# A change to a kernel

A Trainium2 kernel in raw Bass. Each change is traced through the code before it is run; then its result is given, and at the end why.

## The inputs

From the reference program:

~~~python
D_MODEL = 1024
BATCH = 1
SEQ = 1024
DEPTH = 1
DEC_BATCH = 8
DEC_SEQ = 8
PAST_LEN = 2048
PAGE_SIZE = 128
N_HEADS = 8
N_KV_HEADS = 2
REP = N_HEADS // N_KV_HEADS
HEAD_DIM = 64
ATTN_WIDTH = N_HEADS * HEAD_DIM
KV_WIDTH = N_KV_HEADS * HEAD_DIM
WINDOW = 128
ATTN_BLOCK = WINDOW
ROT_DIM = HEAD_DIM // 4
ROPE_THETA = 500000.0
NEG_INF = -1e30
SSM_WIDTH = D_MODEL - ATTN_WIDTH
SSM_GROUP = 16
N_SSM_GROUPS = SSM_WIDTH // SSM_GROUP
SSM_STATE = 64
IN_WIDTH = ATTN_WIDTH + 2 * KV_WIDTH + SSM_WIDTH
PEER_HEADS = 8
N_KEYS = 128
N_EXPERTS = N_KEYS * N_KEYS
PEER_TOPK = 16
PEER_QDIM = 256
PEER_HALF = PEER_QDIM // 2
PEER_CHUNK = 128
RMS_EPS = 1e-5
kernel_name = 'hymba_swa_s5_peer_step'
~~~

The reference program's inputs, by name, type and shape:

~~~text
x_prompt: float32 [1, 1024, 1024]
x_sample: float32 [8, 8, 1024]
cache_k: float32 [1, 8, 128, 2, 64]
cache_v: float32 [1, 8, 128, 2, 64]
state_ssm_re: float32 [1, 8, 32, 64]
state_ssm_im: float32 [1, 8, 32, 64]
norm_mix: float32 [1, 1024]
w_in: float32 [1, 1024, 1280]
b_in: float32 [1, 1280]
attn_sinks: float32 [1, 8]
ssm_lam_re: float32 [1, 32, 64]
ssm_lam_im: float32 [1, 32, 64]
ssm_log_step: float32 [1, 32]
ssm_b_re: float32 [1, 32, 64, 16]
ssm_b_im: float32 [1, 32, 64, 16]
ssm_c_re: float32 [1, 32, 16, 64]
ssm_c_im: float32 [1, 32, 16, 64]
ssm_d: float32 [1, 512]
ssm_w_glu: float32 [1, 512, 512]
ssm_b_glu: float32 [1, 512]
norm_attn_out: float32 [1, 512]
norm_ssm_out: float32 [1, 512]
w_out: float32 [1, 1024, 1024]
norm_ffn: float32 [1, 1024]
peer_w_query: float32 [1, 1024, 2048]
peer_sub_keys: float32 [1, 8, 2, 128, 128]
peer_u: float32 [1, 16384, 1024]
peer_v: float32 [1, 16384, 1024]
norm_final: float32 [1024]
~~~

## The kernel

This version passes the check below. Parts that the changes do not touch are left out, as marked.

~~~python
from contextlib import ExitStack
import concourse.bass as bass
import numpy as np
from concourse import mybir
F32 = mybir.dt.float32
U32 = mybir.dt.uint32
ALU = mybir.AluOpType
ACT = mybir.ActivationFunctionType
AX = mybir.AxisListType
P = 128
D = 1024
KD = D // P
SEQ, NB, DEC = 1024, 8, 8
NS_ROWS = NB * DEC
PT = SEQ // P
ROWS_PAD = (PT + 1) * P
assert 2 * NS_ROWS == P
PAST = 2048
HEADS, KV, REP, HD = 8, 2, 4, 64
AW = HEADS * HD
W = 128
ROT = HD // 4
HALF = ROT // 2
SW = D - AW
# ... lines 25 to 30 left out
IN_W = AW + 2 * KV * HD + SW
U_COL = AW + 2 * KV * HD
# ... lines 33 to 35 left out
SCALE = HD ** -0.5
# ... lines 37 to 41 left out
class Count:
    def __init__(self, sem, step=1):
        self.sem, self.step = sem, step
        self.first = 2 if step == 1 else 1
    def prime(self, eng):
        assert self.step == 1
        eng.sem_inc(self.sem, 1)
    def mark(self, ins):
        ins.then_inc(self.sem, 16 if self.step >= 16 else 1)
    def of(self, eng, t):
        if isinstance(t, int) and t + self.first <= 0:
            return
        eng.wait_ge(self.sem, (t + self.first) * self.step)
    def held(self, eng, t):
        self.of(eng, t)
        eng.nop(nofuse=True)
class Steps:
    def __init__(self, sem):
        self.sem, self.n = sem, 0
    def mark(self, ins):
        self.n += 1
        ins.then_inc(self.sem, 1)
        return self.n
    def chain(self, eng, ins):
        self.mark(ins)
        eng.wait_ge(self.sem, self.n)
class Core:
    def __init__(self, nc, ctx, sems):
        self.nc, self.ctx, self.sems = nc, ctx, sems
    def sb(self, name, shape, dt=F32):
        return self.ctx.enter_context(self.nc.sbuf_tensor(name, shape, dt))
    def ps(self, name, shape):
        return self.ctx.enter_context(self.nc.psum_tensor(name, shape, F32))
    def sem(self, name):
        self.sems.append(self.nc.alloc_semaphore(name=name))
        return self.sems[-1]
    def count(self, name, step=1):
        return Count(self.sem(name), step)
    def steps(self, name):
        return Steps(self.sem(name))
def bcast(ap, n, dim):
    shape = list(ap.shape)
    return ap.unsqueeze(dim).to_broadcast(shape[:dim] + [n] + shape[dim:])
def mix_tokens(nc, sems, a, s, shared):
    with ExitStack() as ctx:
        c = Core(nc, ctx, sems)
        w_in = c.sb("w_in", [P, KD, IN_W])
        w_top, g_attn, ident, half = shared.w_top, shared.g_attn, shared.ident, shared.half
        b_in = c.sb("b_in", [P, IN_W])
# ... lines 91 to 96 stand in the diff
        xT = c.sb("xT", [P, KD, P])
        pj = c.sb("pj", [P, 2, IN_W])
        rt = c.sb("rt", [P, 4, HEADS + KV, HALF])
        qT = c.sb("qT", [P, REP, P])
        kT = c.sb("kT", [P, 2, P])
        vb = c.sb("vb", [P, 2, P])
        sc = c.sb("sc", [P, HEADS, 2 * W])
        pr = c.sb("pr", [P, HEADS, 2 * W])
        ptr = c.sb("ptr", [P, 2 * HEADS, P])
        at = c.sb("at", [P, AW])
        at2 = c.sb("at2", [P, AW])
        aT = c.sb("aT", [P, AW // P, P])
        small = c.sb("small_a", [P, 8, HEADS])
        stat = c.sb("stat_a", [P, 8])
        mx, nm, sd, es, rs, den, rden = (small[:, i, :] for i in range(7))
        ssx, msx, rsx, ssa, msa, rsa = (stat[:, i:i + 1] for i in range(6))
        PJ = c.ps("PJ", [P, 3, 512])
        SC = c.ps("SC", [P, 4, 2, 2 * W])
# ... lines 115 to 124 stand in the diff
                 "qkT_done scored maxed shifted probs_done p_turned ptr_act ptr_dve weighed at_done "
# ... lines 126 to 170 stand in the diff
                    k[n].prime(pool)
                def rstd(t, src, ms, out, width, ready, mid, done):
                    ready.held(pool, t)
# ... lines 174 to 184 stand in the diff
                    pool.tensor_tensor(rt[:, 1], x2, sin, ALU.mult)
                    pool.tensor_tensor(rt[:, 2], x2, cos, ALU.mult)
                    k["rope_mul"].mark(pool.tensor_tensor(rt[:, 3], x1, sin, ALU.mult))
# ... lines 188 to 222 stand in the diff
                    for h in range(HEADS):
# ... lines 224 to 247 stand in the diff
                        ins = nc.vector.tensor_tensor(
# ... lines 249 to 283 stand in the diff
                    k["at_done"].mark(nc.vector.tensor_tensor(
                        at[:].rearrange("p (h d) -> p h d", d=HD), X[:].rearrange("p (h d) -> p h d", d=HD),
                        bcast(rden, HD, 2), ALU.mult))
                    k["at_done"].of(dve, t)
# ... lines 288 to 328 stand in the diff
                    for r in range(REP):
# ... lines 330 to 335 stand in the diff
                        ins = nc.tensor.matmul(SC[:, h // 2, h % 2, :], qT[g * HD:(g + 1) * HD, r, :],
# ... lines 337 to 342 stand in the diff
                    for h in range(HEADS):
                        for w in range(2):
                            n = 2 * h + w
                            ins = nc.tensor.transpose(SCf[:, n * P:(n + 1) * P], pr[:, h, w * W:(w + 1) * W], ident[:])
                    k["p_turned"].mark(ins)
                    k["ptr_act"].of(pe, t)
                    k["ptr_dve"].of(pe, t)
                    k["v_kept"].of(pe, t)
                    k["aT_done"].of(pe, t - 1)
                    for h in range(HEADS):
                        g = h // REP
                        for w in range(2):
# ... lines 355 to 376 stand in the diff
    def __getitem__(self, name):
        if name not in self.sems:
            self.sems[name] = self.core.sem(f"{self.phase}_{name}")
        return self.sems[name]
def mix_samples(nc, sems, a, s, shared):
    with ExitStack() as ctx:
        c = Core(nc, ctx, sems)
        w_top, g_attn, ident, half = shared.w_top, shared.g_attn, shared.ident, shared.half
        R, NK = NS_ROWS, W + DEC
        qkv = c.sb("qkv_s", [R, U_COL])
        xr = c.sb("xr_s", [R, D])
# ... lines 388 to 390 left out
        mask = c.sb("mask_s", [P, NK])
        sink = c.sb("sink_s", [P, KV])
        qT = c.sb("qT_s", [P, NB, REP, DEC])
        kT = c.sb("kT_s", [P, NB, NK])
        sc = c.sb("sc_s", [P, 4, NK])
# ... lines 396 to 401 left out
        at = c.sb("at_s", [R, AW])
        at2 = c.sb("at2_s", [R, AW])
        aT = c.sb("aT_s", [P, AW // P, R])
        mx, nm, sd, es, rs, den, rden = (small[:, i, :] for i in range(7))
        ss, ms, rstd = (stat[0:R, i:i + 1] for i in range(3))
# ... lines 407 to 411 left out
        loads, qkv_in, back_in, stores = c.sem("loads_s"), c.sem("qkv_in"), c.sem("back_in"), c.sem("stores_s")
        with nc.Block() as block:
            @block.sync
            def _(sp):
                sp.dma_start(qkv[:], s["pj"]).then_inc(qkv_in, 16)
                sp.dma_start(kc[:], a["cache_k"].rearrange("b j n -> j b n")).then_inc(loads, 16)
                sp.dma_start(vc[:], a["cache_v"].rearrange("b j n -> j b n")).then_inc(loads, 16)
# ... lines 419 to 425 stand in the diff
                    sp.dma_start(out[:, W - DEC:W, :], s["pj"][:, lo:lo + KV * HD].rearrange("(b i) n -> b i n", i=DEC)).then_inc(stores, 16)
                sp.wait_ge(ev["o_done"], 1)
                sp.dma_start(s["attn_s"], oS[:].rearrange("p n d -> p (n d)")).then_inc(ev["o_out"], 16)
                sp.wait_ge(ev["o_out"], 16)
# ... lines 430 to 434 left out
                sp.wait_ge(ev["x1"], 1)
                for lo in (SEQ, SEQ + R):
                    sp.dma_start(s["x1"][lo:lo + R, :], xr[:]).then_inc(stores, 16)
                sp.wait_ge(stores, 16 * 6)
            @block.gpsimd
            def _(pool):
                pool.wait_ge(ev["ss"], 1)
                pool.tensor_scalar(ms, ss, 1.0 / AW, EPS, ALU.mult, ALU.add).then_inc(ev["ms"], 1)
                pool.wait_ge(ev["ms"], 1)
                pool.tensor_tensor(rstd, ms, half[0:R, :], ALU.pow).then_inc(ev["rstd"], 1)
            @block.scalar
            def _(act):
# ... lines 447 to 450 left out
                act.wait_ge(ev["shifted"], 1)
                for n in range(4):
                    nc.scalar.activation(pr[:, n, :], sc[:, n, :], ACT.Exp, bias=nm[:, n:n + 1], accum_out=rs[:, n:n + 1])
                nc.scalar.activation(es, sd, ACT.Exp).then_inc(ev["probs"], 1)
                act.wait_ge(ev["p_turned"], 1)
# ... lines 456 to 460 left out
            def _(dve):
                dve.wait_ge(ev["k_turned"], 1)
                nc.vector.tensor_copy(kT[:, :, 0:W], KB[:]).then_inc(ev["kT"], 1)
                dve.wait_ge(loads, 16 * 6)
                dve.wait_ge(ev["scored"], 1)
# ... lines 466 to 471 left out
                ins.then_inc(ev["maxed"], 1)
                dve.wait_ge(ev["maxed"], 1)
                nc.vector.tensor_scalar(nm, mx, -1.0, None, ALU.mult)
                nc.vector.tensor_tensor(sd.rearrange("p (g f) -> p g f", g=KV), bcast(sink[:], 2, 2),
                                        mx.rearrange("p (g f) -> p g f", g=KV), ALU.subtract).then_inc(ev["shifted"], 1)
                dve.wait_ge(ev["probs"], 1)
                nc.vector.tensor_tensor(den, rs, es, ALU.add).then_inc(ev["den"], 1)
                dve.wait_ge(ev["den"], 1)
                nc.vector.reciprocal(rden, den).then_inc(ev["rden"], 1)
                dve.wait_ge(ev["rden"], 1)
                dve.wait_ge(ev["weighed"], 1)
                nc.vector.tensor_tensor(oS[:], PO[:, 0, 0:4 * HD].rearrange("p (n d) -> p n d", d=HD),
                                        bcast(rden, HD, 2), ALU.mult).then_inc(ev["o_done"], 1)
                dve.wait_ge(back_in, 16 * NB * KV)
                nc.vector.tensor_tensor_reduce(at2[:], at[:], at[:], 1.0, 0.0, ALU.mult, ALU.add, ss).then_inc(ev["ss"], 1)
                dve.wait_ge(ev["ss"], 1)
                dve.wait_ge(ev["rstd"], 1)
                nc.vector.tensor_scalar(at2[:], at[:], rstd, None, ALU.mult).then_inc(ev["at2"], 1)
                dve.wait_ge(ev["a_turned"], 1)
                nc.vector.tensor_tensor(aT[:], TR[:, 0:4 * R].rearrange("p (k n) -> p k n", n=R), bcast(g_attn[:], R, 2),
                                        ALU.mult).then_inc(ev["aT"], 1)
                dve.wait_ge(ev["mixed"], 1)
# ... lines 494 to 496 left out
                ins.then_inc(ev["x1"], 1)
            @block.tensor
            def _(pe):
# ... lines 500 to 503 left out
                pe.wait_ge(loads, 16 * 6)
# ... lines 505 to 515 left out
                ins.then_inc(ev["scored"], 1)
# ... lines 517 to 521 left out
                ins.then_inc(ev["p_turned"], 1)
# ... lines 523 to 531 left out
                ins.then_inc(ev["weighed"], 1)
                pe.wait_ge(ev["at2"], 1)
                for j in range(AW // P):
                    ins = nc.tensor.transpose(TR[:, j * R:(j + 1) * R], at2[:, j * P:(j + 1) * P], ident[0:R, 0:R])
                ins.then_inc(ev["a_turned"], 1)
                pe.wait_ge(ev["aT"], 1)
# ... lines 538 to 541 left out
                ins.then_inc(ev["mixed"], 1)
class Shared:
    def __init__(self, c):
        self.w_top = c.sb("w_top", [P, AW // P, D])
        self.g_attn = c.sb("g_attn", [P, AW // P])
        self.ident = c.sb("ident", [P, P])
        self.half = c.sb("minus_half", [P, 1])
def run_ssm(nc, sems, a, s):
    with ExitStack() as ctx:
        c = Core(nc, ctx, sems)
        ident = c.sb("ident_c", [P, P])
# ... lines 553 to 583 left out
        loads, u_in, us_in, toe, stores = (c.sem(n) for n in ("loads_m", "u_in", "us_in", "toe_in", "stores_m"))
        copied = c.sem("bu_copied")
        y_copied = c.sem("y_copied")
        def tell(eng, name):
            eng.sem_inc(ev[name], 1)
        def mul(eng, st, dst, x, y, t1, t2, part, neg=False):
# ... lines 590 to 609 left out
        with nc.Block() as block:
            @block.sync
            def _(sp):
                sp.dma_start(lstep[:], a["log_step"]).then_inc(loads, 16)
                for x, part in enumerate(("re", "im")):
                    sp.dma_start(lam[x][:], a[f"lam_{part}"]).then_inc(loads, 16)
                    sp.dma_start(Bm[x][:], a[f"b_{part}"]).then_inc(loads, 16)
                    sp.dma_start(Cm[x][:], a[f"c_{part}"]).then_inc(loads, 16)
                    sp.dma_start(h0[x][:], a[f"h0_{part}"]).then_inc(loads, 16)
                sp.dma_start(dsk[:].rearrange("p g c -> p (g c)"), a["d_skip"].to_broadcast([CH, SW])).then_inc(loads, 16)
                sp.dma_start(ident[:], a["ident"]).then_inc(loads, 16)
                sp.dma_start(U2[:], s["u"][0:SEQ, :].rearrange("(c j) n -> c (j n)", j=L)).then_inc(u_in, 16)
# ... lines 622 to 635 left out
                sp.dma_start(s["y_ssm"][0:SEQ, :].rearrange("(c j) n -> c (j n)", j=L), U2[:]).then_inc(stores, 16)
# ... lines 637 to 659 left out
            def _(act):
                def f(dst, src, func, **kw):
                    ac.chain(act, nc.scalar.activation(dst, src, func, **kw))
                act.wait_ge(loads, 16 * 11)
# ... lines 664 to 676 left out
                for b in range(8):
                    act.wait_ge(ev["u_turned"], b + 1)
                    nc.scalar.activation(XT[:, 4 * b:4 * b + 4, 0:CK], PA[:, b, :].rearrange("p (g n) -> p g n", n=CK),
                                         ACT.Copy).then_inc(ev["xt"], 1)
                act.wait_ge(ev["us_turned"], 1)
                nc.scalar.activation(XT[:, :, CK:NC], PA[:, 0, 0:GRP * NB].rearrange("p (g n) -> p g n", n=NB),
                                     ACT.Copy).then_inc(ev["xt"], 1)
# ... lines 684 to 712 left out
            def _(dve):
                tt, ts = nc.vector.tensor_tensor, nc.vector.tensor_scalar
                def link(ins):
                    dv.chain(dve, ins)
                dve.wait_ge(loads, 16 * 11)
# ... lines 718 to 774 left out
                nc.vector.scalar_tensor_tensor(WC[1][:].rearrange("p q m -> p (q m)"), T1[:], -1.0, T2[:],
                                               ALU.mult, ALU.subtract).then_inc(ev["wc"], 1)
# ... lines 777 to 782 left out
                tt(K16[:, :, 0:CH], K16[:, :, 0:CH], dd[:], ALU.add).then_inc(ev["k16"], 1)
# ... lines 784 to 814 left out
            def _(pe):
                pe.wait_ge(loads, 16 * 11)
# ... lines 817 to 822 left out
                pe.wait_ge(ev["xt"], 1)
# ... lines 824 to 827 left out
                pe.wait_ge(ev["xt"], 9)
# ... lines 829 to 873 left out
class PerTile:
    def __init__(self, sem, per):
        self.sem, self.n, self.base, self.per = sem, 0, 0, per
    def chain(self, eng, t, ins, nop=False):
        self.n += 1
        ins.then_inc(self.sem, 1)
        eng.wait_ge(self.sem, self.n if t is None else self.base + t * self.per + self.n)
# ... lines 881 to 887 left out
def retrieve_experts(nc, sems, a, s):
    with ExitStack() as ctx:
        c = Core(nc, ctx, sems)
        KS, NSLOT, UR, VR, DG = TOPK, EH * TOPK, 8, 4, 4
# ... lines 892 to 898 left out
        w_bot = c.sb("w_bot", [P, SW // P, D])
        w_glu = c.sb("w_glu", [P, SW // P, SW])
        b_glu = c.sb("b_glu", [P, SW])
        g_ffn = c.sb("g_ffn", [P, D])
        g_fin = c.sb("g_fin", [P, D])
        g_ssm = c.sb("g_ssm", [P, SW // P])
        ident = c.sb("ident_d", [P, P])
# ... lines 906 to 909 left out
        xr = c.sb("xr", [P, D])
# ... lines 911 to 915 left out
        S = c.sb("S", [P, EH, KEYS])
# ... lines 917 to 943 left out
        squares = S[:].rearrange("p h n -> p (h n)")
        (ss_y, ms_y, sd_y, rs_y, ss_x, ms_x, sd_x, rs_x, ss_o, ms_o, sd_o, rs_o) = (stat[:, i:i + 1] for i in range(12))
        ACC = c.ps("ACC", [P, 2, 512])
        TQ = c.ps("TQ", [P, 2, 512])
        ZS = c.ps("ZS", [P, 2, 512])
# ... lines 949 to 955 stand in the diff
            "y_gelu y_turned yT_done z_done zb_done gate_y sd_y_done yn_done yn_turned ynT_done bot_done xr_done "
            "sd_x_done xn_done xn_turned xnT_done q_a q_b q_c q_d qT_a qT_b qT_c qT_d s_a s_b S_a S_b topped_a topped_b "
            "idx_ready nmax_done ex_done gate_ready idx_taken first_taken last_taken xn_taken gate_taken acc_begun acc_taken "
            "ss_o_done ms_y_done ms_x_done ms_o_done sd_o_done out_ready out_stored").split()}
        u_in = [c.sem(f"u_in{i}") for i in range(UR)]
        v_in = [c.sem(f"v_in{i}") for i in range(VR)]
        dots = c.sem("dots_done")
        pv = c.sem("v_used")
        gelus, wgts, diags = c.sem("gelus"), c.sem("weights_done"), c.sem("diags_done")
        dch = PerTile(c.sem("dve_steps_e"), DVE_STEPS)
        def ring_in(eng, sems, t, s_):
            n = len(sems)
            eng.wait_ge(sems[s_ % n], t * (16 * NSLOT // n) + 16 * (s_ // n + 1))
# ... lines 969 to 973 left out
        with nc.Block() as block:
            @block.sync
            def _(sp):
                def load_y(t):
                    k["yn_turned"].held(sp, t - 1)
                    y_in.mark(sp.dma_start(y[:], s["y_ssm"][bass.ts(t, P), :]))
                def load_xr(t):
                    k["acc_begun"].held(sp, t - 1)
                    xr_in.mark(sp.dma_start(xr[:], s["x1"][bass.ts(t, P), :]))
                def out(t, n):
                    k["out_ready"].held(sp, t)
                    dst = a["y"][bass.ts(t, P), :] if n == P else a["y"][SEQ:SEQ + n, :]
# ... lines 986 to 988 left out
                    sp.sem_inc(k["out_stored"].sem, 1)
                k["out_stored"].prime(sp)
                load_y(0)
                load_xr(0)
                sp.dma_start(ident[:], a["ident"]).then_inc(early, 16)
# ... lines 994 to 1002 stand in the diff
                sp.dma_start(wq[:], a["w_query"].rearrange("(k p) n -> p k n", p=P)).then_inc(weights, 16)
                load_y(1)
                with sp.Fori(0, PT - 1) as t:
# ... lines 1006 to 1008 left out
                load_xr(PT)
                out(PT - 1, P)
                out(PT, NS_ROWS)
            @block.gpsimd
            def _(pool):
                def gather(ring, table, which, col, sems, s_):
                    pool.indirect_dma_start(
                        out=ring[:, s_ % len(sems), :], out_offset=None, in_=a[table],
                        in_offset=bass.IndirectOffsetOnAxis(ap=which[:, col:col + 1], axis=0)
# ... lines 1018 to 1046 left out
            def _(act):
# ... lines 1048 to 1128 left out
                act.wait_ge(early, 64)
# ... lines 1130 to 1142 left out
            def _(dve):
# ... lines 1144 to 1162 left out
                def prepare(t, h, j):
# ... lines 1164 to 1193 left out
                    elif h in (4, 5) and j % 2 == 1:
# ... lines 1195 to 1199 left out
                        if i == 7:
                            dve.sem_inc(k[f"topped_{n}"].sem, 1)
# ... lines 1202 to 1240 left out
                def product(t, h, j):
# ... lines 1242 to 1246 left out
                    V.tensor_tensor_reduce(row, row, xn[:], 1.0, 0.0, ALU.mult, ALU.add, dot[:, s_:s_ + 1]).then_inc(dots, 1)
# ... lines 1248 to 1265 left out
                def retrieve(turn, t):
# ... lines 1267 to 1282 left out
                    n, slots = (NS_ROWS, NSLOT // 2) if turn == "samples" else (P, NSLOT)
                    sum_out(t, n, t * NSLOT + slots)
                    norm_out(t, n)
                for n in ("zb_done yn_done ynT_done xr_done xn_done topped_a topped_b first_taken last_taken idx_taken idx_ready nmax_done gate_ready "
                          "acc_taken ss_o_done ms_y_done ms_x_done ms_o_done out_ready").split():
# ... lines 1288 to 1296 stand in the diff
                for j in range(KS):
                    product(0, 0, j)
                    prepare(1, 0, j)
                dch.loop_begins()
                with dve.Fori(0, PT - 1) as t:
                    retrieve("steady", t)
                dch.turn_ends()
                retrieve("eighth", PT - 1)
                dch.turn_ends()
                retrieve("samples", PT)
            @block.tensor
            def _(pe):
                def prepare(t, h, j):
                    at = (h, j)
                    if at == (0, 4):
                        k["y_gelu"].of(pe, t)
                        k["xnT_done"].of(pe, t - 1)
                        for n in range(SW // P):
                            ins = nc.tensor.transpose(TQ[:, 0, n * P:(n + 1) * P], y[:, n * P:(n + 1) * P], ident[:])
                        k["y_turned"].mark(ins)
                    elif at == (0, 9):
# ... lines 1318 to 1364 left out
                def begin(t):
                    k["xr_done"].of(pe, t)
                    k["acc_taken"].of(pe, t - 1)
                    for b in range(2):
                        ins = nc.tensor.matmul(ACC[:, b, :], ident[:], xr[:, 512 * b:512 * b + 512],
                                               start=True, stop=False)
                    k["acc_begun"].mark(ins)
                def add_v(t, s_, last):
                    pe.wait_ge(diags, t * NSLOT + s_ + 1)
                    ring_in(pe, v_in, t, s_)
                    for b in range(2):
                        ins = nc.tensor.matmul(ACC[:, b, :], dg[:, s_ % DG, :], v_ring[:, s_ % VR, 512 * b:512 * b + 512],
                                               start=False, stop=last)
                    ins.then_inc(pv, 1)
                def retrieve(turn, t):
                    begin(t)
                    last = (NSLOT // 2 if turn == "samples" else NSLOT) - 1
                    for h, u, prep in blocks(turn, t):
                        for j in range(KS):
                            s_ = KS * (h - 1) + j
                            add_v(t, s_, s_ == last)
                            if prep:
                                prepare(*prep, j)
                for n in ("y_turned z_done yn_turned bot_done xn_turned q_a q_b q_c q_d s_a s_b acc_begun").split():
# ... lines 1389 to 1397 stand in the diff
                with pe.Fori(0, PT - 1) as t:
                    retrieve("steady", t)
                retrieve("eighth", PT - 1)
                retrieve("samples", PT)
# ... lines 1402 to 1415 left out
def host_layout(x):
    f = {n: np.ascontiguousarray(np.asarray(v)) for n, v in x.items()}
    rows = np.zeros((ROWS_PAD, D), np.float32)
    rows[:SEQ] = f["x_prompt"].reshape(SEQ, D)
# ... lines 1420 to 1422 left out
    pos[SEQ:SEQ + NS_ROWS] = np.tile(PAST + np.arange(DEC), NB)
    inv = np.float32(500000.0) ** (-np.arange(HALF, dtype=np.float32) * np.float32(2.0) / np.float32(ROT))
    ang = pos[:, None] * inv[None, :].astype(np.float32)
    rope = np.concatenate([np.cos(ang), np.sin(ang)], axis=1).astype(np.float32)
    q, key = np.arange(P)[:, None], np.arange(W)[None, :]
    off = np.float32(NEG / SCALE)
    mask = np.zeros((ROWS_PAD, 2 * W), np.float32)
    for t in range(PT):
        own = np.where(key <= q, 0, off)
        before = np.where((key > q) & (t > 0), 0, off)
# ... lines 1433 to 1439 left out
    out = {
        "x": rows, "rope": rope, "mask": mask, "mask_s": mask_s,
        "ident": np.eye(P, dtype=np.float32), "fold": np.tile(np.eye(P // 2, P, dtype=np.float32), (2, 1)),
# ... lines 1443 to 1447 left out
        "g_ffn": f["norm_ffn"].reshape(1, D), "g_final": f["norm_final"].reshape(1, D),
        "sink": f["attn_sinks"].reshape(1, HEADS),
        "sink_s": np.ascontiguousarray(np.broadcast_to(
            f["attn_sinks"].reshape(KV, 1, REP, 1), (KV, 4, REP, DEC)).reshape(KV, P).T),
        "w_out": f["w_out"][0], "w_glu": f["ssm_w_glu"][0], "b_glu": f["ssm_b_glu"].reshape(1, SW),
# ... lines 1453 to 1458 left out
        "d_skip": f["ssm_d"].reshape(1, SW),
# ... lines 1460 to 1465 left out
OUTPUTS = {
    "y": (SEQ + NS_ROWS, D), "new_k_prompt": (W, KV * HD), "new_v_prompt": (W, KV * HD),
    "ssm_re_prompt": (P, PAIRS), "ssm_im_prompt": (P, PAIRS),
    "new_k_sample": (NB, W, KV * HD), "new_v_sample": (NB, W, KV * HD),
# ... lines 1470 to 1476 stand in the diff
    import concourse.bacc as bacc
    from concourse.bass_utils import run_bass_kernel_spmd
    nc = bacc.Bacc("TRN2", target_bir_lowering=False, num_devices=1)
    laid = host_layout(inputs)
# ... lines 1481 to 1495 left out
    return (got["y"][:SEQ].reshape(1, SEQ, D), got["y"][SEQ:].reshape(NB, DEC, D),
# ... lines 1497 to 1500 left out
~~~

## The check

Each version is built for the chip and then run in the instruction-level simulator with its race detector on. The run must end, and the outputs must be finite and agree with the reference within bounds. A version can fail by a data race, a semaphore race, a deadlock, NaN or inf, wrong values, a read of memory that it has not written, or a refusal by the build. The simulator fills memory that was never written with NaN and refuses most reads of bytes that still belong to an earlier tile.

## Change 1, to the kernel above

~~~diff
--- before.py
+++ after.py
@@ -91,6 +91,7 @@
         g_mix = c.sb("g_mix", [P, KD])
         sink = c.sb("sink", [P, HEADS])
         xt = c.sb("xt", [P, 2, D])
+        xk = c.sb("xk", [P, 2, D])
         rope = c.sb("rope", [P, 2, 2 * HALF])
         mask = c.sb("mask", [P, 2, 2 * W])
         xs = c.sb("xs", [P, D])
@@ -115,10 +116,11 @@
         X = c.ps("X", [P, 512])
         QK = SC[:, 2:4, :, :].rearrange("p b c n -> p (b c n)")
         SCf = SC[:, :, :, :].rearrange("p b c n -> p (b c n)")
-        weights = c.sem("weights_in")
+        weights, w_in_in, late = c.sem("weights_in"), c.sem("w_in_in"), c.sem("late_in")
         kept = c.sem("kv_out")
         zeroed = c.sem("zeroed_a")
-        tile_in = c.count("tile_in", 48)
+        x_in = [c.sem("x_in_even"), c.sem("x_in_odd")]
+        tables_in, xk_in = c.count("tables_in", 32), c.count("xk_in", 16)
         u_out = c.count("u_out", 16)
         x1_out = c.count("x1_out", 16)
         names = ("ssx_done rsx_done xs_done x_turned xT_done projected pj_done roped v_kept qk_turned "
@@ -126,45 +128,71 @@
                  "ssa_done rsa_done at2_done a_turned aT_done mixed x1_done msx_done msa_done rope_mul "
                  "den_done rden_done").split()
         k = {n: c.count(n) for n in names}
-        N_W = 8
-        def load(eng, t, p):
-            tile_in.mark(eng.dma_start(xt[:, p, :], a["x"][bass.ts(t, P), :]))
-            tile_in.mark(eng.dma_start(rope[:, p, :], a["rope"][bass.ts(t, P), :]))
-            tile_in.mark(eng.dma_start(mask[:, p, :], a["mask"][bass.ts(t, P), :]))
+        N_W = 4
+        W_COLS = ((0, 512), (512, U_COL), (U_COL, IN_W))
+        def x_is_in(eng, t, p):
+            eng.wait_ge(x_in[p], (t - p + 2) * 8)
+        def steps(eng, step):
+            step(0, 0, first=True)
+            with eng.Fori(0, PT // 2 - 1) as i:
+                step(i * 2 + 1, 1)
+                step(i * 2 + 2, 0)
+            step(PT - 1, 1, last=True)
         with nc.Block() as block:
             @block.sync
             def _(sp):
-                def prologue():
-                    load(sp, 0, 0)
-                    sp.dma_start(w_in[:], a["w_in"].rearrange("(k p) n -> p k n", p=P)).then_inc(weights, 16)
-                    sp.dma_start(b_in[:], a["b_in"].to_broadcast([P, IN_W])).then_inc(weights, 16)
-                    sp.dma_start(g_mix[:], a["g_mix"]).then_inc(weights, 16)
-                    sp.dma_start(g_attn[:], a["g_attn"]).then_inc(weights, 16)
-                    sp.dma_start(sink[:], a["sink"].to_broadcast([P, HEADS])).then_inc(weights, 16)
-                    sp.dma_start(ident[:], a["ident"]).then_inc(weights, 16)
-                    sp.dma_start(w_top[:], a["w_out"][0:AW, :].rearrange("(k p) n -> p k n", p=P)).then_inc(weights, 16)
-                    sp.dma_start(half[:], a["minus_half"]).then_inc(weights, 16)
-                def step(t, p):
-                    load(sp, t + 1, 1 - p)
-                    k["pj_done"].held(sp, t + 1)
-                    u_out.mark(sp.dma_start(s["u"][bass.ts(t + 1, P), :], pj[:, 1 - p, U_COL:]))
+                def load_x(t, p):
+                    k["xs_done"].held(sp, t - 2)
+                    sp.dma_start(xt[:, p, :], a["x"][bass.ts(t, P), :]).then_inc(x_in[p], 16)
+                def load_tables(t, p):
+                    k["maxed"].held(sp, t - 2)
+                    tables_in.held(sp, t - 1)
+                    tables_in.mark(sp.dma_start(rope[:, p, :], a["rope"][bass.ts(t, P), :]))
+                    tables_in.mark(sp.dma_start(mask[:, p, :], a["mask"][bass.ts(t, P), :]))
+                def load_residual(t, p):
+                    xk_in.held(sp, t - 1)
+                    xk_in.mark(sp.dma_start(xk[:, p, :], a["x"][bass.ts(t, P), :]))
+                def store_x1(t, p):
                     k["x1_done"].held(sp, t)
-                    x1_out.mark(sp.dma_start(s["x1"][bass.ts(t, P), :], xt[:, p, :]))
-                    u_out.held(sp, t + 1)
-                    x1_out.held(sp, t)
-                prologue()
-                k["pj_done"].held(sp, 0)
-                u_out.mark(sp.dma_start(s["u"][0:P, :], pj[:, 0, U_COL:]))
-                u_out.held(sp, 0)
-                with sp.Fori(0, PT // 2) as i:
-                    for p in range(2):
-                        step(i * 2 + p, p)
+                    x1_out.mark(sp.dma_start(s["x1"][bass.ts(t, P), :], xk[:, p, :]))
+                def store_u(t, p):
+                    k["pj_done"].held(sp, t)
+                    u_out.held(sp, t - 1)
+                    u_out.mark(sp.dma_start(s["u"][bass.ts(t, P), :], pj[:, p, U_COL:]))
+                def step(t, p, first=False, last=False):
+                    if not last:
+                        load_x(t + 2, p)
+                    load_tables(t + 1, 1 - p)
+                    if not first:
+                        store_x1(t - 1, 1 - p)
+                        x1_out.held(sp, t - 1)
+                    if not last:
+                        load_residual(t + 1, 1 - p)
+                    store_u(t + 1, 1 - p)
+                load_x(0, 0)
+                load_x(1, 1)
+                sp.dma_start(ident[:], a["ident"]).then_inc(weights, 16)
+                sp.dma_start(g_mix[:], a["g_mix"]).then_inc(weights, 16)
+                sp.dma_start(half[:], a["minus_half"]).then_inc(weights, 16)
+                sp.dma_start(b_in[:], a["b_in"].to_broadcast([P, IN_W])).then_inc(weights, 16)
+                w_rows = a["w_in"].rearrange("(k p) n -> p k n", p=P)
+                for lo, hi in W_COLS:
+                    sp.dma_start(w_in[:, :, lo:hi], w_rows[:, :, lo:hi]).then_inc(w_in_in, 16)
+                load_tables(0, 0)
+                sp.dma_start(sink[:], a["sink"].to_broadcast([P, HEADS])).then_inc(late, 16)
+                sp.dma_start(g_attn[:], a["g_attn"]).then_inc(late, 16)
+                sp.dma_start(w_top[:], a["w_out"][0:AW, :].rearrange("(k p) n -> p k n", p=P)).then_inc(late, 16)
+                load_residual(0, 0)
+                store_u(0, 0)
+                steps(sp, step)
                 k["roped"].held(sp, PT)
                 sp.dma_start(a["new_k_prompt"], pj[:, 1, AW:AW + KV * HD]).then_inc(kept, 16)
                 sp.dma_start(a["new_v_prompt"], pj[:, 1, AW + KV * HD:U_COL]).then_inc(kept, 16)
                 sp.dma_start(s["pj"], pj[0:NS_ROWS, 0, 0:U_COL]).then_inc(kept, 16)
-                sp.dma_start(s["x_s"], xt[0:NS_ROWS, 0, :]).then_inc(kept, 16)
-                sp.wait_ge(kept, 16 * 4)
+                store_x1(PT - 1, 1)
+                sp.wait_ge(kept, 16 * 3)
+                x1_out.held(sp, PT - 1)
+                u_out.held(sp, PT)
             @block.gpsimd
             def _(pool):
                 for n in ("roped", "rsx_done", "msx_done", "v_kept", "rsa_done", "msa_done", "rope_mul"):
@@ -174,11 +202,17 @@
                     mid.mark(pool.tensor_scalar(ms, src, 1.0 / width, EPS, ALU.mult, ALU.add))
                     mid.held(pool, t)
                     done.mark(pool.tensor_tensor(out, ms, half[:], ALU.pow))
+                def rstd_x(t):
+                    k["xs_done"].held(pool, t - 1)
+                    rstd(t, ssx, msx, rsx, D, k["ssx_done"], k["msx_done"], k["rsx_done"])
+                def rstd_a(t):
+                    rstd(t, ssa, msa, rsa, AW, k["ssa_done"], k["msa_done"], k["rsa_done"])
                 def rotate(t, p):
                     heads = pj[:, p, 0:AW + KV * HD].rearrange("p (h d) -> p h d", d=HD)
                     x1, x2 = heads[:, :, 0:HALF], heads[:, :, HALF:ROT]
                     cos = bcast(rope[:, p, 0:HALF], HEADS + KV, 1)
                     sin = bcast(rope[:, p, HALF:], HEADS + KV, 1)
+                    tables_in.held(pool, t)
                     k["pj_done"].held(pool, t)
                     k["roped"].held(pool, t - 1)
                     pool.tensor_tensor(rt[:, 0], x1, cos, ALU.mult)
@@ -188,35 +222,38 @@
                     k["rope_mul"].held(pool, t)
                     pool.tensor_tensor(x1, rt[:, 0], rt[:, 1], ALU.subtract)
                     k["roped"].mark(pool.tensor_tensor(x2, rt[:, 2], rt[:, 3], ALU.add))
-                def step(t, p):
+                def step(t, p, first=False, last=False):
+                    if not first:
+                        rstd_a(t - 1)
                     k["weighed"].held(pool, t - 1)
                     k["v_kept"].mark(pool.tensor_copy(vb[:, p, :], pj[:, p, AW + KV * HD:U_COL]))
-                    rstd(t + 1, ssx, msx, rsx, D, k["ssx_done"], k["msx_done"], k["rsx_done"])
+                    if not last:
+                        rstd_x(t + 2)
                     rotate(t + 1, 1 - p)
-                    rstd(t, ssa, msa, rsa, AW, k["ssa_done"], k["msa_done"], k["rsa_done"])
                 pool.memset(kT[:, 1, :], 0.0).then_inc(zeroed, 1)
                 pool.memset(vb[:, 1, :], 0.0).then_inc(zeroed, 1)
                 pool.wait_ge(weights, 16 * N_W)
-                rstd(0, ssx, msx, rsx, D, k["ssx_done"], k["msx_done"], k["rsx_done"])
+                rstd_x(0)
+                rstd_x(1)
                 rotate(0, 0)
-                with pool.Fori(0, PT // 2) as i:
-                    for p in range(2):
-                        step(i * 2 + p, p)
+                steps(pool, step)
+                rstd_a(PT - 1)
             @block.scalar
             def _(act):
                 for n in ("ssx_done", "qkT_done", "probs_done", "ptr_act"):
                     k[n].prime(act)
                 def squares(t, p):
-                    tile_in.of(act, t)
+                    x_is_in(act, t, p)
                     k["x_turned"].of(act, t - 1)
+                    k["msx_done"].of(act, t - 1)
                     k["ssx_done"].mark(nc.scalar.activation(xs[:], xt[:, p, :], ACT.Square, accum_out=ssx))
-                def step(t, p):
+                def step(t, p, first=False, last=False):
                     k["qk_turned"].of(act, t)
                     k["scored"].of(act, t - 1)
-                    act.wait_ge(zeroed, 2)
+                    if first:
+                        act.wait_ge(zeroed, 2)
                     nc.scalar.activation(qT[:].rearrange("p r n -> p (r n)"), QK[:, 0:512], ACT.Copy)
                     k["qkT_done"].mark(nc.scalar.activation(kT[:, p, :], QK[:, 512:512 + P], ACT.Copy))
-                    squares(t + 1, 1 - p)
                     k["shifted"].of(act, t)
                     k["p_turned"].of(act, t - 1)
                     k["den_done"].of(act, t - 1)
@@ -224,24 +261,27 @@
                         nc.scalar.activation(pr[:, h, :], sc[:, h, :], ACT.Exp, bias=nm[:, h:h + 1],
                                              accum_out=rs[:, h:h + 1])
                     k["probs_done"].mark(nc.scalar.activation(es, sd, ACT.Exp))
+                    if not last:
+                        squares(t + 2, p)
                     k["p_turned"].of(act, t)
                     k["weighed"].of(act, t - 1)
                     nc.scalar.activation(ptr[:, 0:4, :].rearrange("p a n -> p (a n)"), SCf[:, 0:512], ACT.Copy)
                     k["ptr_act"].mark(nc.scalar.activation(
                         ptr[:, 4:8, :].rearrange("p a n -> p (a n)"), SCf[:, 512:1024], ACT.Copy))
                 squares(0, 0)
-                with act.Fori(0, PT // 2) as i:
-                    for p in range(2):
-                        step(i * 2 + p, p)
+                squares(1, 1)
+                steps(act, step)
             @block.vector
             def _(dve):
                 for n in ("xs_done", "xT_done", "pj_done", "maxed", "shifted", "ptr_dve", "at_done", "ssa_done",
                           "at2_done", "aT_done", "x1_done", "den_done", "rden_done"):
                     k[n].prime(dve)
-                def project(t, p):
+                def normalise(t, p):
                     k["rsx_done"].of(dve, t)
                     k["ssx_done"].of(dve, t)
+                    x_is_in(dve, t, p)
                     k["xs_done"].mark(nc.vector.tensor_scalar(xs[:], xt[:, p, :], rsx, None, ALU.mult))
+                def take_columns(t):
                     k["x_turned"].of(dve, t)
                     k["projected"].of(dve, t - 1)
                     for b in range(2):
@@ -249,35 +289,14 @@
                             xT[:, 4 * b:4 * b + 4, :], PJ[:, b, :].rearrange("p (k n) -> p k n", n=P),
                             bcast(g_mix[:, 4 * b:4 * b + 4], P, 2), ALU.mult)
                     k["xT_done"].mark(ins)
+                def take_projection(t, p):
                     k["projected"].of(dve, t)
-                    tile_in.of(dve, t)
+                    u_out.of(dve, t - 2)
                     k["v_kept"].of(dve, t - 2)
-                    for b, (lo, hi) in enumerate(((0, 512), (512, U_COL), (U_COL, IN_W))):
+                    for b, (lo, hi) in enumerate(W_COLS):
                         ins = nc.vector.tensor_tensor(pj[:, p, lo:hi], PJ[:, b, 0:hi - lo], b_in[:, lo:hi], ALU.add)
                     k["pj_done"].mark(ins)
-                def step(t, p):
-                    k["scored"].of(dve, t)
-                    k["probs_done"].of(dve, t - 1)
-                    tile_in.held(dve, t)
-                    for h in range(HEADS):
-                        ins = nc.vector.tensor_tensor_reduce(
-                            sc[:, h, :], SC[:, h // 2, h % 2, :], mask[:, p, :], SCALE, sink[:, h:h + 1],
-                            ALU.add, ALU.max, mx[:, h:h + 1])
-                    k["maxed"].mark(ins)
-                    k["maxed"].of(dve, t)
-                    nc.vector.tensor_scalar(nm, mx, -1.0, None, ALU.mult)
-                    k["shifted"].mark(nc.vector.tensor_tensor(sd, sink[:], mx, ALU.subtract))
-                    project(t + 1, 1 - p)
-                    k["probs_done"].of(dve, t)
-                    k["at_done"].of(dve, t - 1)
-                    k["den_done"].mark(nc.vector.tensor_tensor(den, rs, es, ALU.add))
-                    k["den_done"].of(dve, t)
-                    k["rden_done"].mark(nc.vector.reciprocal(rden, den))
-                    k["p_turned"].of(dve, t)
-                    k["weighed"].of(dve, t - 1)
-                    nc.vector.tensor_copy(ptr[:, 8:12, :].rearrange("p a n -> p (a n)"), SCf[:, 1024:1536])
-                    k["ptr_dve"].mark(nc.vector.tensor_copy(
-                        ptr[:, 12:16, :].rearrange("p a n -> p (a n)"), SCf[:, 1536:2048]))
+                def divide(t):
                     k["weighed"].of(dve, t)
                     k["rden_done"].of(dve, t)
                     k["at2_done"].of(dve, t - 1)
@@ -288,41 +307,101 @@
                     k["a_turned"].of(dve, t - 1)
                     k["ssa_done"].mark(nc.vector.tensor_tensor_reduce(at2[:], at[:], at[:], 1.0, 0.0,
                                                                       ALU.mult, ALU.add, ssa))
+                def normalise_out(t):
                     k["ssa_done"].of(dve, t)
                     k["rsa_done"].of(dve, t)
                     k["at2_done"].mark(nc.vector.tensor_scalar(at2[:], at[:], rsa, None, ALU.mult))
+                def take_out_columns(t):
                     k["a_turned"].of(dve, t)
+                    k["mixed"].of(dve, t - 1)
                     k["aT_done"].mark(nc.vector.tensor_tensor(
                         aT[:], X[:].rearrange("p (k n) -> p k n", n=P), bcast(g_attn[:], P, 2), ALU.mult))
+                def add_residual(t, p):
                     k["mixed"].of(dve, t)
+                    xk_in.of(dve, t)
                     for b in range(2):
-                        half_row = xt[:, p, 512 * b:512 * b + 512]
+                        half_row = xk[:, p, 512 * b:512 * b + 512]
                         ins = nc.vector.tensor_tensor(half_row, PJ[:, b, :], half_row, ALU.add)
                     k["x1_done"].mark(ins)
+                def step(t, p, first=False, last=False):
+                    if not first:
+                        divide(t - 1)
+                    normalise(t + 1, 1 - p)
+                    if not first:
+                        normalise_out(t - 1)
+                    take_columns(t + 1)
+                    if not first:
+                        take_out_columns(t - 1)
+                    k["scored"].of(dve, t)
+                    k["probs_done"].of(dve, t - 1)
+                    tables_in.held(dve, t)
+                    for h in range(HEADS):
+                        ins = nc.vector.tensor_tensor_reduce(
+                            sc[:, h, :], SC[:, h // 2, h % 2, :], mask[:, p, :], SCALE, sink[:, h:h + 1],
+                            ALU.add, ALU.max, mx[:, h:h + 1])
+                    k["maxed"].mark(ins)
+                    k["maxed"].of(dve, t)
+                    nc.vector.tensor_scalar(nm, mx, -1.0, None, ALU.mult)
+                    k["shifted"].mark(nc.vector.tensor_tensor(sd, sink[:], mx, ALU.subtract))
+                    if not first:
+                        add_residual(t - 1, 1 - p)
+                    k["probs_done"].of(dve, t)
+                    k["at_done"].of(dve, t - 1)
+                    k["den_done"].mark(nc.vector.tensor_tensor(den, rs, es, ALU.add))
+                    k["den_done"].of(dve, t)
+                    k["rden_done"].mark(nc.vector.reciprocal(rden, den))
+                    take_projection(t + 1, 1 - p)
+                    k["p_turned"].of(dve, t)
+                    k["weighed"].of(dve, t - 1)
+                    nc.vector.tensor_copy(ptr[:, 8:12, :].rearrange("p a n -> p (a n)"), SCf[:, 1024:1536])
+                    k["ptr_dve"].mark(nc.vector.tensor_copy(
+                        ptr[:, 12:16, :].rearrange("p a n -> p (a n)"), SCf[:, 1536:2048]))
                 dve.wait_ge(weights, 16 * N_W)
-                project(0, 0)
-                with dve.Fori(0, PT // 2) as i:
-                    for p in range(2):
-                        step(i * 2 + p, p)
+                normalise(0, 0)
+                take_columns(0)
+                take_projection(0, 0)
+                dve.wait_ge(late, 16 * 3)
+                steps(dve, step)
+                divide(PT - 1)
+                normalise_out(PT - 1)
+                take_out_columns(PT - 1)
+                add_residual(PT - 1, 1)
             @block.tensor
             def _(pe):
                 for n in ("x_turned", "projected", "qk_turned", "scored", "p_turned", "weighed", "a_turned", "mixed"):
                     k[n].prime(pe)
-                def project(t):
+                def turn_x(t):
                     k["xs_done"].of(pe, t)
-                    k["x1_done"].of(pe, t - 2)
                     k["pj_done"].of(pe, t - 1)
                     for j in range(KD):
                         ins = nc.tensor.transpose(PJ[:, j // 4, (j % 4) * P:(j % 4 + 1) * P],
                                                   xs[:, j * P:(j + 1) * P], ident[:])
                     k["x_turned"].mark(ins)
+                def project(t):
                     k["xT_done"].of(pe, t)
-                    for b, (lo, hi) in enumerate(((0, 512), (512, U_COL), (U_COL, IN_W))):
+                    for b in (2, 0, 1):
+                        lo, hi = W_COLS[b]
+                        if isinstance(t, int) and t == 0:
+                            pe.wait_ge(w_in_in, 16 * 3)
+                        if b == 0:
+                            k["x1_done"].of(pe, t - 2)
                         for j in range(KD):
                             ins = nc.tensor.matmul(PJ[:, b, 0:hi - lo], xT[:, j, :], w_in[:, j, lo:hi],
                                                    start=(j == 0), stop=(j == KD - 1))
                     k["projected"].mark(ins)
-                def step(t, p):
+                def turn_out(t):
+                    k["at2_done"].of(pe, t)
+                    for j in range(AW // P):
+                        ins = nc.tensor.transpose(X[:, j * P:(j + 1) * P], at2[:, j * P:(j + 1) * P], ident[:])
+                    k["a_turned"].mark(ins)
+                def mix(t):
+                    k["aT_done"].of(pe, t)
+                    for b in range(2):
+                        for j in range(AW // P):
+                            ins = nc.tensor.matmul(PJ[:, b, :], aT[:, j, :], w_top[:, j, 512 * b:512 * b + 512],
+                                                   start=(j == 0), stop=(j == AW // P - 1))
+                    k["mixed"].mark(ins)
+                def step(t, p, first=False, last=False):
                     k["roped"].of(pe, t)
                     k["ptr_act"].of(pe, t - 1)
                     k["ptr_dve"].of(pe, t - 1)
@@ -330,6 +409,9 @@
                         nc.tensor.transpose(QK[:, r * P:(r + 1) * P], pj[:, p, r * P:(r + 1) * P], ident[:])
                     k["qk_turned"].mark(nc.tensor.transpose(
                         QK[:, 512:512 + P], pj[:, p, AW:AW + KV * HD], ident[:]))
+                    turn_x(t + 1)
+                    if not first:
+                        turn_out(t - 1)
                     k["qkT_done"].of(pe, t)
                     for h in range(HEADS):
                         g, r = divmod(h, REP)
@@ -337,6 +419,9 @@
                                                kT[g * HD:(g + 1) * HD, :, :].rearrange("p a n -> p (a n)"),
                                                start=True, stop=True)
                     k["scored"].mark(ins)
+                    if not first:
+                        k["xT_done"].of(pe, t + 1)
+                        mix(t - 1)
                     project(t + 1)
                     k["probs_done"].of(pe, t)
                     k["maxed"].of(pe, t)
@@ -355,22 +440,14 @@
                             ins = nc.tensor.matmul(X[:, h * HD:(h + 1) * HD], ptr[:, 2 * h + w, :],
                                                    vb[:, w, g * HD:(g + 1) * HD], start=(w == 0), stop=(w == 1))
                     k["weighed"].mark(ins)
-                    k["at2_done"].of(pe, t)
-                    for j in range(AW // P):
-                        ins = nc.tensor.transpose(X[:, j * P:(j + 1) * P], at2[:, j * P:(j + 1) * P], ident[:])
-                    k["a_turned"].mark(ins)
-                    k["aT_done"].of(pe, t)
-                    k["pj_done"].of(pe, t + 1)
-                    for b in range(2):
-                        for j in range(AW // P):
-                            ins = nc.tensor.matmul(PJ[:, b, :], aT[:, j, :], w_top[:, j, 512 * b:512 * b + 512],
-                                                   start=(j == 0), stop=(j == AW // P - 1))
-                    k["mixed"].mark(ins)
                 pe.wait_ge(weights, 16 * N_W)
+                turn_x(0)
                 project(0)
-                with pe.Fori(0, PT // 2) as i:
-                    for p in range(2):
-                        step(i * 2 + p, p)
+                pe.wait_ge(late, 16 * 3)
+                steps(pe, step)
+                turn_out(PT - 1)
+                k["pj_done"].of(pe, PT)
+                mix(PT - 1)
 class Once:
     def __init__(self, core, phase):
         self.core, self.phase, self.sems = core, phase, {}
@@ -419,7 +496,7 @@
                 sp.dma_start(vn[:], s["pj"][:, AW + KV * HD:U_COL].rearrange("(b i) n -> i b n", i=DEC)).then_inc(loads, 16)
                 sp.dma_start(mask[:], a["mask_s"]).then_inc(loads, 16)
                 sp.dma_start(sink[:], a["sink_s"]).then_inc(loads, 16)
-                sp.dma_start(xr[:], s["x_s"]).then_inc(loads, 16)
+                sp.dma_start(xr[:], a["x"][SEQ:SEQ + R, :]).then_inc(loads, 16)
                 for n, lo in (("k", AW), ("v", AW + KV * HD)):
                     out = a[f"new_{n}_sample"]
                     sp.dma_start(out[:, 0:W - DEC, :], a[f"cache_{n}"][:, DEC:W, :]).then_inc(stores, 16)
@@ -949,7 +1026,7 @@
         OP = c.ps("OP", [P, 2, 512])
         acc = ACC[:].rearrange("p b n -> p (b n)")
         weights = c.sem("weights_e")
-        early = c.sem("weights_e1")
+        early, bottom = c.sem("weights_e1"), c.sem("weights_e2")
         y_in, xr_in = c.count("y_in", 16), c.count("xr_in", 16)
         stored = c.sem("stored_e")
         k = {n: c.count(n) for n in (
@@ -994,9 +1071,9 @@
                 sp.dma_start(w_glu[:], a["w_glu"].rearrange("(k p) n -> p k n", p=P)).then_inc(early, 16)
                 sp.dma_start(b_glu[:], a["b_glu"].to_broadcast([P, SW])).then_inc(early, 16)
                 sp.dma_start(g_ssm[:], a["g_ssm"]).then_inc(early, 16)
-                sp.dma_start(w_bot[:], a["w_out"][AW:D, :].rearrange("(k p) n -> p k n", p=P)).then_inc(weights, 16)
+                sp.dma_start(w_bot[:], a["w_out"][AW:D, :].rearrange("(k p) n -> p k n", p=P)).then_inc(bottom, 16)
+                sp.dma_start(g_ffn[:], a["g_ffn"].to_broadcast([P, D])).then_inc(bottom, 16)
                 sp.dma_start(fold[:], a["fold"]).then_inc(weights, 16)
-                sp.dma_start(g_ffn[:], a["g_ffn"].to_broadcast([P, D])).then_inc(weights, 16)
                 sp.dma_start(g_fin[:], a["g_final"].to_broadcast([P, D])).then_inc(weights, 16)
                 sp.dma_start(place[:], a["place"].to_broadcast([P, NCAND])).then_inc(weights, 16)
                 sp.dma_start(keys[:].rearrange("d c n -> d (c n)"), a["keys"]).then_inc(weights, 16)
@@ -1288,9 +1365,12 @@
                     k[n].prime(dve)
                 dve.sem_inc(dots, UR)
                 dve.wait_ge(early, 64)
-                dve.wait_ge(weights, 16 * 7)
                 for h in range(EH):
                     for j in range(KS):
+                        if (h, j) == (2, 0):
+                            dve.wait_ge(bottom, 16 * 2)
+                        elif (h, j) == (3, 0):
+                            dve.wait_ge(weights, 16 * 5)
                         prepare(0, h, j)
                 take_first(0, False)
                 take_rest(0, False)
@@ -1389,9 +1469,12 @@
                     k[n].prime(pe)
                 pe.sem_inc(pv, VR)
                 pe.wait_ge(early, 64)
-                pe.wait_ge(weights, 16 * 7)
                 for h in range(EH):
                     for j in range(KS):
+                        if (h, j) == (2, 0):
+                            pe.wait_ge(bottom, 16 * 2)
+                        elif (h, j) == (3, 0):
+                            pe.wait_ge(weights, 16 * 5)
                         prepare(0, h, j)
                 for j in range(KS):
                     prepare(1, 0, j)
@@ -1470,7 +1553,7 @@
     "ssm_re_sample": (P, PAIRS, NB), "ssm_im_sample": (P, PAIRS, NB),
 }
 SCRATCH = {
-    "u": (ROWS_PAD, SW), "x1": (ROWS_PAD, D), "pj": (NS_ROWS, U_COL), "x_s": (NS_ROWS, D),
+    "u": (ROWS_PAD, SW), "x1": (ROWS_PAD, D), "pj": (NS_ROWS, U_COL),
     "attn_s": (P, 4 * HD), "y_ssm": (ROWS_PAD, SW),
 }
 def kernel(**inputs):
~~~

### Trace

1. Hunks in order.
   - Adds `xk` [P,2,D].
   - `tile_in` becomes `x_in[2]`, `tables_in`(32) and `xk_in`(16). `weights` is split into `weights` (4), `w_in_in` (3) and `late` (3).
   - SP queue rewritten. Scratch `x_s` is dropped.
   - Pool, ACT, DVE and PE steps are skewed: the tail of tile t-1 (divide, rms, mix, residual) moves into step t, and squares run two tiles ahead.
   - PJ banks 0-2, the X bank and the four SC banks get a new order.
   - `mix_samples` loads `xr` from `a["x"]`.
   - The expert phase moves `w_bot` and `g_ffn` to `bottom`, leaving 5 loads on `weights`, with waits at (2,0) and (3,0).

2. Loop cover. `steps` runs t=0; then i=0..2 gives (1,1),(2,0)...(5,1),(6,0); then (7,1). Parity matches t. Squares run for 0, 1 and t+2 for t=0..6, so 0..8. `rstd_x` covers the same set, `turn_x`/`project` 0..8, residuals 0..7. The tail calls supply divide, `turn_out`, `mix` and `rstd_a` for 7. Each tile is handled once.

3. Semaphore values. `x_is_in` waits `(t - p + 2) * 8`: t=0,p=0 gives 16; t=1,p=1 gives 16; t=2 gives 32; t=8 gives 80, the fifth even load. `load_x(t+2,p)` waits `xs_done(t)`, whose normalise had waited for the slot's previous load, so one load per slot semaphore is in flight. `tables_in` counts two 16s per tile, and `tables_in.held(sp, t - 1)` precedes each new pair. `xk_in`, `u_out` and `x1_out` each wait for their predecessor. No partial DMA counts of two tiles can mix, which matters because the Trainium skill's DMA page says that two DMAs in flight sharing a semaphore can fill one another's count.

4. First trips. `load_x(1,1)` needs `xs_done` >= 1, the DVE prime. `load_tables(0,0)` has -2 and -1, both returning early. `msx_done.of(act, -1)` needs 1; Pool primes `msx_done`. `take_projection(0,0)` and `(1,1)` call `u_out.of` with -2 and -1; first=1 makes both return. At t=1 in the loop `x1_out.held(sp, t - 1)` waits 16, the store just issued.

5. Does `xs` have two writers at once? ACT squares(t) waits `x_turned(t-1)`; DVE normalise(t) waits `ssx_done(t)`; PE `turn_x(t)` waits `xs_done(t)`. That is one chain. `ssx` is rewritten only after `msx_done(t-1)`. `rsx` and `msx` are rewritten after `xs_done(t-1)`, which followed `rsx_done(t-1)`.

6. PJ banks 0 and 1. In PE step t, `turn_x(t+1)` waits `pj_done(t)`. The earlier residual read of mix(t-2) was waited for inside project(t), through `k["x1_done"].of(pe, t - 2)` at b==0. Next `xT_done(t+1)` precedes `mix(t-1)`, so the column copy is finished. project(t+1) writes bank 2 first; its last reader is `take_projection(t)`, covered by `pj_done(t)`. Before b==0 it waits `x1_done(t-1)`, covering both residual halves. DVE reading banks 0 and 1 while PE writes bank 2 is a different bank. In the tail `pj_done(PT)` precedes `mix(7)`.

7. X bank. weighed(t-1), divide(t-1), `turn_out(t-1)` after `at2_done`, `take_out_columns(t-1)`, then weighed(t) after the kept `k["aT_done"].of(pe, t - 1)`. `aT` is rewritten after `mixed(t-1)`; `at2` after `a_turned(t-1)`. Ordered.

8. SC. QK transposes still wait `ptr_act` and `ptr_dve` of t-1. Scores follow `qkT_done(t)`; probability transposes follow `maxed` and `probs_done`. ACT copies SCf 0:1024 (two banks) and DVE the other two. While ACT reads QK, PE now writes PJ and X only. The zeroing wait moved under `first`, but ACT keeps that order for all later steps.

9. Slot reuse. `xk[1-p]`: `store_x1(t-1)`, then `x1_out.held`, then `load_residual(t+1)`. `mask` slot: `maxed(t-2)`. Could `rope` be overwritten while Pool reads it? `maxed(t-2)` follows scored, `qk_turned` and `roped(t-2)`, so no. `pj` slot: the removed end-of-step `u_out` wait is replaced by `u_out.of(dve, t - 2)`; `v_kept(t-2)` remains, and the query/key transposes of t-2 precede scored(t-1). `rden` of t-1 is read by divide before `at_done(t-1)`, which gates its rewrite.

10. Is there a cycle? Step t, middle trip t=3.
    - DVE: divide(2) needs weighed(2), PE step 2. normalise(4) needs `rsx_done(4)`, Pool step 2, from squares(4), ACT step 2, whose x load is SP step 2 after `xs_done(2)`. normalise_out(2) needs `rsa_done(2)`, the first act of Pool step 3, after `ssa_done(2)`.
    - PE: `turn_x(4)` and `turn_out(2)` come in the order DVE produces them; scored(3) needs no later DVE work; `mix(2)` needs `aT_done(2)`, issued before DVE waits `scored(3)`. project's x1 wait is met by `add_residual(2)`, which needs only `mixed(2)` and a residual loaded at SP step 1.
    - ACT: probs(3), then squares(5) after `x_turned(4)`.
    - Pool: `v_kept(3)` comes before the `ssx_done(5)` wait; rotate(4) uses tables issued at the start of SP step 3.
    - SP: x1(2) then u(4), the DVE order.
    The last trip drops squares and x loads consistently. No cycle appears.

11. Weights. SP issues 4 on `weights` (ident, g_mix, half, b_in), matching `N_W = 4`; 3 column pieces of `w_in`; and sink, g_attn, w_top on `late`. PE waits 48 on `w_in_in` before its first product. DVE and PE wait `late` before first use, which is in the steps or later. `late` is issued before `store_u(0,0)` can block SP.

12. Space. `xk` costs 8 KiB. The phase is about 137 KiB per partition (w_in 40, w_top 16, pj 10, then many of 8 or less), under the roughly 208 KiB usable. The residual add has one PSUM input, legal for VectorE.

13. Samples. `xr` takes rows SEQ..SEQ+63 of the input, the same bytes tile 8 copied into `x_s`. `loads` still has six sources. Final `kept` is 3 increments, matching `16 * 3`; x1 and u stores are also awaited.

14. Experts. `bottom` receives 2, `weights` 5 (fold, g_fin, place, keys, wq), `early` 4. Is `w_bot` or `g_ffn` read before (2,0), or are wq, keys or place read before (3,0)? The deciding prepare lines are left out; printed ones put the gelu transpose at (0,4), the next branch at (0,9) and top-k at h=4,5. Whether ACT or Pool holds another wait on the old 7 is also left out; ACT's printed wait is only `early`. The changed waits sit before `prepare` at their step, so later reads on the same engine follow.

15. Weighing: no printed line leaves an access unordered. The riskiest new access is `mix(t-1)` sharing PJ with `turn_x` and `project`, closed by `k["xT_done"].of(pe, t + 1)` and the x1 wait at b==0. The remaining doubt is the unseen prepare schedule, where a read too early would be a race. The expectation is a pass.

Verdict before the run: it passes the check (chance of passing: 81 in 100).

### Result

The version passed the check.

## Why change 1 passed

A near version failed with a semaphore race:

~~~text
SemaphoreRace: Activation (I-408) waits for semaphore $105 x_in >= 16, which can be met by SP (I-53) (incremented it to 16) and also by SP (I-56) (incremented it to 32): on hardware the wait may pass after either.
~~~

From that version to this one:

~~~diff
--- before.py
+++ after.py
@@ -120,5 +120,6 @@
         kept = c.sem("kv_out")
         zeroed = c.sem("zeroed_a")
-        x_in, tables_in, xk_in = c.count("x_in", 16), c.count("tables_in", 32), c.count("xk_in", 16)
+        x_in = [c.sem("x_in_even"), c.sem("x_in_odd")]
+        tables_in, xk_in = c.count("tables_in", 32), c.count("xk_in", 16)
         u_out = c.count("u_out", 16)
         x1_out = c.count("x1_out", 16)
@@ -130,4 +131,6 @@
         N_W = 4
         W_COLS = ((0, 512), (512, U_COL), (U_COL, IN_W))
+        def x_is_in(eng, t, p):
+            eng.wait_ge(x_in[p], (t - p + 2) * 8)
         def steps(eng, step):
             step(0, 0, first=True)
@@ -141,10 +144,12 @@
                 def load_x(t, p):
                     k["xs_done"].held(sp, t - 2)
-                    x_in.mark(sp.dma_start(xt[:, p, :], a["x"][bass.ts(t, P), :]))
+                    sp.dma_start(xt[:, p, :], a["x"][bass.ts(t, P), :]).then_inc(x_in[p], 16)
                 def load_tables(t, p):
                     k["maxed"].held(sp, t - 2)
+                    tables_in.held(sp, t - 1)
                     tables_in.mark(sp.dma_start(rope[:, p, :], a["rope"][bass.ts(t, P), :]))
                     tables_in.mark(sp.dma_start(mask[:, p, :], a["mask"][bass.ts(t, P), :]))
                 def load_residual(t, p):
+                    xk_in.held(sp, t - 1)
                     xk_in.mark(sp.dma_start(xk[:, p, :], a["x"][bass.ts(t, P), :]))
                 def store_x1(t, p):
@@ -153,4 +158,5 @@
                 def store_u(t, p):
                     k["pj_done"].held(sp, t)
+                    u_out.held(sp, t - 1)
                     u_out.mark(sp.dma_start(s["u"][bass.ts(t, P), :], pj[:, p, U_COL:]))
                 def step(t, p, first=False, last=False):
@@ -238,5 +244,5 @@
                     k[n].prime(act)
                 def squares(t, p):
-                    x_in.of(act, t)
+                    x_is_in(act, t, p)
                     k["x_turned"].of(act, t - 1)
                     k["msx_done"].of(act, t - 1)
@@ -274,5 +280,5 @@
                     k["rsx_done"].of(dve, t)
                     k["ssx_done"].of(dve, t)
-                    x_in.of(dve, t)
+                    x_is_in(dve, t, p)
                     k["xs_done"].mark(nc.vector.tensor_scalar(xs[:], xt[:, p, :], rsx, None, ALU.mult))
                 def take_columns(t):
~~~

It could most easily have broken at the two opening `x` loads. `load_x(0, 0)` and `load_x(1, 1)` are issued back to back: the second waits only for `xs_done` 1, which the DVE prime supplies, so both are in flight. `x_in = [c.sem("x_in_even"), c.sem("x_in_odd")]` gives each slot its own semaphore, and `(t - p + 2) * 8` gives 16 for tiles 0 and 1 and 32 for tile 2. Within a slot, `load_x(t + 2, p)` waits `xs_done` of t, and `normalise` of t waits `x_is_in`, so one load per semaphore is in flight.

The near version had a single `x_in` count of step 16, read by `x_in.of(act, t)`. ACT's wait for tile 0 was `x_in >= 16`. The message says that I-53 (to 16) and I-56 (to 32) can each meet it; they are likely the loads of tiles 0 and 1.

The rule comes from the message, and the Trainium skill's DMA page agrees: two DMAs in flight must not share a semaphore on which a wait counts one of them and not the other, because one's engine completions can fill the other's count. The four loads on `weights` may share one, since every wait on it asks for all 64. The other new waits in that diff, such as `tables_in.held(sp, t - 1)`, keep one tile's transfers in flight per semaphore; no run of a version lacking only those is shown.

On a chip. No chip run of this version is shown, and a pass in the simulator leaves that open.

The trace in hindsight. The forecast was right. Step 3 decided it: it counted 16, 16, 32 and 80 for `x_is_in` and tied one load per slot to `xs_done`, the very point on which the near version failed. Steps 4 to 11 and 13 recount correctly.

Step 12 is false in one number: "about 137 KiB per partition". The printed allocations of that phase, `xk` included, sum to about 133 KiB; the conclusion of ample room stands.

Step 14 rested on left-out `prepare` lines. The pass settles that doubt for the simulator: no read of `w_bot`, `g_ffn` or the five later weights came before its wait. It also settles the cycle question of step 10.

To carry over. When a change lets two loads be in flight at once, check that no wait meant for one of them can be met by the other's increments: give each slot its own, or make each issue wait for its predecessor, and recount the first waits.
